# A change to a kernel

A Trainium2 kernel in raw Bass. Each change is traced through the code before it is run; then its result is given, and at the end why.

## The inputs

From the reference program:

~~~python
D_MODEL = 1024
BATCH = 1
SEQ = 512
DEPTH = 2
N_MIXERS = 2
N_HEADS = 8
QK_NOPE_DIM = 128
QK_ROPE_DIM = 64
V_HEAD_DIM = 128
Q_LORA_RANK = 512
KV_LORA_RANK = 256
ROPE_THETA = 10000.0
Q_BLOCK = 128
POOL_WINDOWS = (2, 4, 8, 16)
N_POOL_GROUPS = len(POOL_WINDOWS)
POOL_GROUP_DIM = D_MODEL // N_POOL_GROUPS
D_FF_DENSE = 2688
N_EXPERTS = 8
TOP_K = 2
D_FF_EXPERT = 1344
MOE_BLOCK = 256
RMS_EPS = 1e-6
N_MLA_LAYERS = (DEPTH + 1) // 2
N_POOL_LAYERS = DEPTH // 2
kernel_name = "hybrid_mla_pool_moe_decoder"
_drawn_inputs = setup_inputs
def setup_inputs(seed: int = 0) -> dict:
    key = jax.random.key(seed)
    ks = iter(jax.random.split(key, 32))
    def w(shape, fan_in):
        return jax.random.normal(next(ks), shape, jnp.float32) * (fan_in ** -0.5)
    def gain(shape):
        return 1.0 + 0.05 * jax.random.normal(next(ks), shape, jnp.float32)
    LA, LB = N_MLA_LAYERS, N_POOL_LAYERS
    x = jax.random.normal(next(ks), (BATCH, SEQ, D_MODEL), jnp.float32)
    positions = (jnp.arange(SEQ, dtype=jnp.int32)[None, :]
                 + jax.random.randint(next(ks), (BATCH, 1), 0, 1024, dtype=jnp.int32))
    return {
        "x": x,
        "positions": positions,
        "attn_norm": gain((DEPTH, D_MODEL)),
        "ffn_norm": gain((DEPTH, D_MODEL)),
        "mla_w_down": w((LA, D_MODEL, Q_LORA_RANK + KV_LORA_RANK + QK_ROPE_DIM), D_MODEL),
        "mla_q_norm": gain((LA, Q_LORA_RANK)),
        "mla_w_uq": w((LA, Q_LORA_RANK, N_HEADS * (QK_NOPE_DIM + QK_ROPE_DIM)), Q_LORA_RANK),
        "mla_kv_norm": gain((LA, KV_LORA_RANK)),
        "mla_w_ukv": w((LA, KV_LORA_RANK, N_HEADS * (QK_NOPE_DIM + V_HEAD_DIM)), KV_LORA_RANK),
        "mla_w_o": w((LA, N_HEADS * V_HEAD_DIM, D_MODEL), N_HEADS * V_HEAD_DIM),
        "pool_w": w((LB, N_POOL_GROUPS, POOL_GROUP_DIM, POOL_GROUP_DIM), POOL_GROUP_DIM),
        "pool_scale": gain((LB, D_MODEL)),
        "ffn_w_gate": w((LA, D_MODEL, D_FF_DENSE), D_MODEL),
        "ffn_w_up": w((LA, D_MODEL, D_FF_DENSE), D_MODEL),
        "ffn_w_down": w((LA, D_FF_DENSE, D_MODEL), D_FF_DENSE),
        "moe_router": w((LB, D_MODEL, N_EXPERTS), D_MODEL),
        "moe_w_gate": w((LB, N_EXPERTS, D_MODEL, D_FF_EXPERT), D_MODEL),
        "moe_w_up": w((LB, N_EXPERTS, D_MODEL, D_FF_EXPERT), D_MODEL),
        "moe_w_down": w((LB, N_EXPERTS, D_FF_EXPERT, D_MODEL), D_FF_EXPERT),
        "final_norm": gain((D_MODEL,)),
    }
def setup_inputs(seed=0):
    import zlib
    import numpy as np
    out = dict(_drawn_inputs(seed))
    spreads = {}
    factors = {'mla_q_norm': 2.741}
    for name, (base, spread) in spreads.items():
        noise = np.random.default_rng([zlib.crc32(name.encode()), seed]).standard_normal(out[name].shape)
        drawn = base * np.exp(spread * noise) if base else spread * noise
        out[name] = __import__('jax').numpy.asarray(drawn.astype(out[name].dtype))
    for name, factor in factors.items():
        out[name] = (out[name] * factor).astype(out[name].dtype)
    return out
~~~

## The kernel

This version passes the check below. Parts that the changes do not touch are left out, as marked.

~~~python
from contextlib import ExitStack
import concourse.bass as bass
import numpy as np
from concourse import mybir
F32 = mybir.dt.float32
F32R = mybir.dt.float32r
BF16 = mybir.dt.bfloat16
I32 = mybir.dt.int32
ACT = mybir.ActivationFunctionType
ALU = mybir.AluOpType
AX = mybir.AxisListType
P = 128
# ... lines 13 to 18 left out
ROPE = 64
VD = 128
QR = 512
KVR = 256
DOWN = QR + KVR + ROPE
# ... lines 24 to 28 left out
FE = 1344
FEF = FE // P
FTAIL = FE - FEF * P
# ... lines 32 to 38 left out
C = 144
CH = C // 2
NARROW = 128
JMAX = E + 2 * S // (C + 1) + 1
# ... lines 43 to 45 left out
YPIECES = 2 * (FI - 2)
YZERO = -(-(JMAX - E) * C // YPIECES)
# ... lines 48 to 52 left out
NU = 18
RAWS = 9
HIS = 6
# ... lines 56 to 61 left out
UNIT = 1024
# ... lines 63 to 65 left out
class plan_weights:
    def __init__(self):
        self.at = {}
# ... lines 69 to 82 left out
        for _ in range(3):
            for _ in range((FEF - 2) // 2):
                add("step", (None,) * 6, range(6))
            add("tail", (None,) * 8, (0, 1, 6, 7, 2, 3, 4, 5), twice=(1,))
        last, uses, seen = {}, [0] * STAGES, {}
# ... lines 88 to 92 left out
        for place, times in seen.items():
# ... lines 94 to 98 left out
            if place[0] == "tail":
# ... lines 100 to 113 left out
def trunk(nc, a, out):
    plan = plan_weights()
    with ExitStack() as ctx:
        base = {}
        def sb(name, shape, dt=F32):
            t = ctx.enter_context(nc.sbuf_tensor(name, shape, dt))
            base[name] = nc.sbuf_base - 4 * int(np.prod(shape[1:]))
            return t
        def over(name, shape, host, at=0, dt=F32R):
            return nc.alloc_sbuf_tensor_at(name, shape, dt, offset=base[host] + 4 * at)
        def sem(name):
            return ctx.enter_context(nc.semaphore(name))
        bank = [ctx.enter_context(nc.psum_tensor(f"bank{b}", [P, 512], F32)) for b in range(8)]
        w_hi = sb("w_hi", [P, SLOTS, UNIT], F32R)
        w_lo = sb("w_lo", [P, SLOTS, UNIT], F32R)
        stage_own = sb("stage_own", [P, STAGES_OWN, UNIT])
        big_hi = sb("big_hi", [P, 8 * S], F32R)
        big_lo = sb("big_lo", [P, 8 * S], F32R)
        act_hi_mem = sb("act_hi_mem", [P, 6 * S], F32R)
        act_lo_mem = sb("act_lo_mem", [P, 6 * S], F32R)
        h = sb("h", [P, T, D])
        scratch = sb("scratch", [P, 9216])
        cos_t = sb("cos_t", [P, T, ROPE])
        sin_t = sb("sin_t", [P, T, ROPE])
        ident = sb("ident", [P, P])
        ident_b = sb("ident_b", [P, P], BF16)
        causal = sb("causal", [P, P], BF16)
        ones_b = sb("ones_b", [P, P], BF16)
        before_b = sb("before_b", [P, P], BF16)
        zeros = sb("zeros", [P, P])
        band = sb("band", [P, 4, P + WMAX])
        band0 = sb("band0", [P, 4, WMAX])
        krT = sb("krT", [P, S])
        qr_now = sb("qr_now", [P, S])
        router = sb("router", [P, KD, E])
        eps_t = sb("eps_t", [P, 1])
        warm = sb("warm", [P, 1])
        sumsq = sb("sumsq", [P, 24])
        rms = sb("rms", [P, 24])
        neg_max = sb("neg_max", [P, 8])
        row_sum = sb("row_sum", [P, 8])
        row_inv = sb("row_inv", [P, 8])
        picked = sb("picked", [P, T, E], BF16)
        gate0 = sb("gate0", [P, T])
        gate1 = sb("gate1", [P, T])
        dest = sb("dest", [P, 2 * T], I32)
        table = sb("table", [1, 32], I32)
        from_y = sb("from_y", [P, 2 * T], I32)
        gate_y = sb("gate_y", [P, 2 * T])
        spare_b = sb("spare_b", [P, T], BF16)
        slot_vals = sb("slot_vals", [P, T, 8])
        slot_info = sb("slot_info", [P, 8])
        slot_at = sb("slot_at", [P, 4], I32)
        posi = sb("posi", [P, T], I32)
        iota_e = sb("iota_e", [P, E])
        iota_j = sb("iota_j", [1, NJ])
        qn_hi, qn_lo, kn_hi, kn_lo = (over(name, [P, 2, S], "h", 2 * S * n)
                                      for n, name in enumerate(("qn_hi", "qn_lo", "kn_hi", "kn_lo")))
        q2 = over("q2", [P, 2, S], "big_hi", 6 * S)
        rotated = [over(f"rotated{t}", [P, H, 2, ROPE], "scratch", at) for t, at in enumerate((0, 1024, 3072, 4096))]
        kr_hi = over("kr_hi", [P, S], "krT")
        kr_lo = over("kr_lo", [P, S], "qr_now")
        raw_home = [("w_lo", 2 * UNIT * n) for n in range(4)] + [("big_lo", 2 * UNIT * n) for n in range(2)] + [
            ("stage_own", 2 * UNIT * n) for n in (1, 2, 0)]
        hi_home = [("w_hi", 2 * UNIT * n) for n in range(4)] + [("big_hi", 2 * UNIT * n) for n in range(2)]
        u_raw = [over(f"u_raw{n}", [P, 2 * UNIT], host, at, F32) for n, (host, at) in enumerate(raw_home)]
        u_lo = [over(f"u_lo{n}", [P, 2 * UNIT], host, at) for n, (host, at) in enumerate(raw_home)]
        u_hi = [over(f"u_hi{n}", [P, 2 * UNIT], host, at) for n, (host, at) in enumerate(hi_home)]
        nx_hi = over("nx_hi", [P, KD, P], "act_hi_mem")
# ... lines 183 to 188 stand in the diff
        slot_of = over("slot_of", [P, T, P], "act_hi_mem", 2048, F32)
        late = over("late", [P, 16 * T], "act_lo_mem", 2048, F32)
        gain_last = over("gain_last", [P, D], "krT", 0, F32)
        hnT_hi, hnT_lo = (m[:, :].rearrange("p (k s) -> p k s", k=8) for m in (big_hi, big_lo))
        oT_hi, oT_lo, zT_hi, zT_lo = hnT_hi, hnT_lo, hnT_hi, hnT_lo
        cqT_hi, cqT_lo = (m[:, 0:4 * S].rearrange("p (k s) -> p k s", k=4) for m in (act_hi_mem, act_lo_mem))
        ckvT_hi, ckvT_lo = (m[:, 4 * S:6 * S].rearrange("p (k s) -> p k s", k=2) for m in (act_hi_mem, act_lo_mem))
        f_hi, f_lo = (m[:, 0:FG * S].rearrange("p (k s) -> p k s", k=FG) for m in (act_hi_mem, act_lo_mem))
        def view(at, n, k=None):
            v = scratch[:, at:at + n]
            return v if k is None else v.rearrange("p (k n) -> p k n", k=k)
        xn = view(0, T * D, T)
        zero_rows = scratch[:, 0:D]
        cn = view(5120, 1792, 2)
        krope_tmp = view(6912, 128, 2)
        gain_c = view(7040, QR + KVR)
        freq = view(5120, ROPE // 2)
        posf = view(5152, T)
        angle, turns, folded, over = (view(5184 + P * n, P, T) for n in range(4))
# ... lines 208 to 243 left out
        def n_landings(u, n):
            s, at = u % RAWS, u % NU
            each = n_dmas(s) + n_dmas(s + RAWS)
            return (n + u // NU) * (16 * each) + 16 * (n_dmas(s) + (n_dmas(at) if at >= RAWS else 0))
        def n_size(u):
            at = u % NU
            if at == NU - 1:
                return FTAIL, UNIT
# ... lines 252 to 355 left out
        n_landed = [sem(f"n_landed{s}") for s in range(RAWS)]
        n_hi = sem("n_hi")
        n_lo = sem("n_lo")
        n_used = sem("n_used")
        n_silu = sem("n_silu")
        n_prod = sem("n_prod")
        n_turned = sem("n_turned")
        n_act_hi = sem("n_act_hi")
# ... lines 364 to 397 left out
        def _(sp):
            def load(name, j, pieces, i=0, job=0):
                back = plan.back(name, j)
                if name in ("step", "tail"):
# ... lines 402 to 413 left out
            def rows(name, k):
# ... lines 415 to 417 left out
            for k in range(4):
                rows("down", k)
            x_in(1)
            for k in range(4, 6):
                rows("down", k)
            x_in(2)
            x_in(3)
            for k in range(6, 8):
                rows("down", k)
# ... lines 427 to 434 left out
            for k in range(8):
                rows("wo", k)
# ... lines 437 to 460 left out
            def expert_job(job, final=False):
# ... lines 462 to 479 left out
                load("tail", 0, lambda st: [(st, down_rows((FEF - 2) * P))], 0, job)
                load("tail", 1, lambda st: [(cols(st, 8, P)[:, :, q * FTAIL:(q + 1) * FTAIL],
                                             expert_cols(w, e, FEF, FTAIL)) for q, w in enumerate((m_gate, m_up))], 0, job)
                sp.wait_ge(scattered, 16 * 2 * T)
                sp.wait_ge(xT_done, 1)
                load("tail", 2, lambda st: [(st, down_rows((FEF - 1) * P))], 0, job)
                load("tail", 3, lambda st: [(st[0:FTAIL, :], down_rows(FEF * P, FTAIL))], 0, job)
                if not final:
                    for j, (w, f) in enumerate(((m_gate, 0), (m_up, 0), (m_gate, 1), (m_up, 1))):
                        load("tail", 4 + j, lambda st: [(cols(st, 8, P), expert_cols(w, e_next, f))], 0, job)
# ... lines 490 to 494 left out
            def unit(u, e, n):
                at = u % NU
                if 6 <= u < RAWS:
                    name, j, i = (("step", 3, 3), ("step", 5, 3), ("tail", 1, 0))[u - 6]
                    sp.wait_ge(expert_used, plan.unit(name, j, i, before_last) + (1 + AHEAD - plan.split))
                sp.wait_ge(n_used, n * NU + (u + 1))
                raw, sem_ = u_raw[u % RAWS], n_landed[u % RAWS]
                for f in range(3):
# ... lines 503 to 509 left out
                    elif at == NU - 1 and f == 2:
                        sp.dma_start(raw[0:FTAIL, 0:D], m_down[bass.ds(e, 1), FEF * P:FE, :].rearrange("o p n -> p (o n)")
# ... lines 512 to 521 left out
            for u in range(RAWS):
                unit(u, e_first, 0)
            with sp.Fori(0, narrow) as n:
# ... lines 525 to 527 left out
                for u in range(RAWS, NU + RAWS):
# ... lines 529 to 531 left out
            for u in range(RAWS, NU):
                unit(u, e, narrow)
            for t in range(T):
                sp.wait_ge(out_ready, t + 1)
                sp.dma_start(out[0, t * P:(t + 1) * P, :], h[:, t, :]).then_inc(out_stored, 16)
            sp.wait_ge(out_stored, 16 * T)
        @block.gpsimd
        def _(pool):
            steps = [0]
            def link(ins):
                steps[0] += 1
                ins.then_inc(pool_step, 1)
                pool.wait_ge(pool_step, steps[0])
            g = nc.gpsimd
            g.memset(eps_t[:, :], EPS).then_inc(eps_ready, 1)
            g.memset(ident[:, :], 0.0)
            link(g.memset(ident_b[:, :], 0.0))
            for m in (ident, ident_b):
                last = g.affine_select(out=m[:, :], in_=m[:, :], compare_op=ALU.not_equal, fill=1.0, base=0,
                                       pattern=[[-1, P]], channel_multiplier=1)
            last.then_inc(consts_ready, 1)
            g.memset(causal[:, :], 0.0)
            g.memset(zeros[:, :], 0.0)
            g.memset(ones_b[:, :], 1.0)
            link(g.memset(before_b[:, :], 1.0))
            g.affine_select(out=causal[:, :], in_=causal[:, :], compare_op=ALU.is_ge, fill=NEG, base=0,
                            pattern=[[-1, P]], channel_multiplier=1)
            g.affine_select(out=before_b[:, :], in_=before_b[:, :], compare_op=ALU.is_ge, fill=0.0, base=-1,
                            pattern=[[1, P]], channel_multiplier=-1).then_inc(consts_ready, 1)
            pool.dma_start(gain_c[:, 0:QR], a["mla_q_norm"].partition_broadcast(P).rearrange("p o d -> p (o d)")
                           ).then_inc(gainc_landed, 16)
            pool.dma_start(gain_c[:, QR:], a["mla_kv_norm"].partition_broadcast(P).rearrange("p o d -> p (o d)")
                           ).then_inc(gainc_landed, 16)
            pool.dma_start(router[:, :, :], a["moe_router"][0].rearrange("(k p) e -> p k e", p=P),
                           allow_slow_non_contiguous=True).then_inc(router_landed, 16)
            g.iota(iota_e[:, :], [[1, E]], base=0, channel_multiplier=0, allow_small_or_imprecise_dtypes=True
                   ).then_inc(iotas_ready, 1)
            g.iota(slot_vals[:, :, :], [[P, T], [0, 8]], base=0, channel_multiplier=1, allow_small_or_imprecise_dtypes=True
                   ).then_inc(iotas_ready, 1)
            g.iota(iota_j[:, :], [[1, NJ]], base=0, channel_multiplier=0, allow_small_or_imprecise_dtypes=True
                   ).then_inc(iotas_ready, 1)
            for n, w in enumerate(WINDOWS):
                g.memset(band[:, n, :], 1.0 / w)
# ... lines 575 to 581 left out
            for n, w in enumerate(WINDOWS):
# ... lines 583 to 587 left out
                link(g.tensor_tensor(band[:, n, 0:P], band[:, n, 0:P], ident[:, :], ALU.subtract))
                link(g.tensor_tensor(band0[:, n, :], band0[:, n, :], ident[:, 0:WMAX], ALU.subtract))
# ... lines 590 to 605 left out
            for i in range(FI):
# ... lines 607 to 613 left out
                if i < E - 1:
                    at = (i + 1) * C + P if i else (E - 1) * C
                    rows = min(C - P if i else P, JMAX * C - YPIECES * YZERO - at)
                    pool.dma_start(ybuf[at:at + rows, :], zero_rows[0:rows, :]).then_inc(zero_stored, 16)
# ... lines 618 to 684 left out
        def _(act):
# ... lines 686 to 691 left out
            def split(name, j, i=0, job=0, n=UNIT, parts=P):
                st, sl = plan.stage(name, j), plan.slot(name, j, i)
                act.wait_ge(landed[st], plan.landed(name, j, i, job))
                s.copy(w_hi[0:parts, sl, 0:n], stage(st)[0:parts, 0:n]).then_inc(weight_hi, 1)
# ... lines 696 to 698 left out
            def norm_hi(q, t, banks=(0, 1)):
                act.wait_ge(xnT_done, q + 1)
                for b in range(2):
                    last = s.copy(hnT_hi[:, 4 * b:4 * b + 4, t * P:(t + 1) * P],
# ... lines 703 to 724 left out
            def c_hi(t):
                act.wait_ge(cT_done, t + 1)
                tok = slice(t * P, (t + 1) * P)
                s.copy(cqT_hi[:, :, tok], bank[2][:, :].rearrange("p (k n) -> p k n", k=4))
                s.copy(kr_hi[:, tok], bank[3][:, 2 * P:3 * P])
                s.copy(ckvT_hi[:, :, tok], bank[3][:, 0:2 * P].rearrange("p (k n) -> p k n", k=2)).then_inc(cT_hi, 1)
# ... lines 731 to 760 left out
            def k_out(pair, hd):
                act.wait_ge(k_done, 2 * pair + (hd + 1))
                s.copy(kn_hi[:, hd, :], bank[5][:, :]).then_inc(k_hi, 1)
            def q2_out(pair, hd):
                act.wait_ge(q2_done, 2 * pair + (hd + 1))
                s.copy(q2[:, hd, :], bank[4][:, :]).then_inc(q2_ready, 1)
# ... lines 767 to 785 left out
            def attention(pair, more, between):
# ... lines 787 to 794 left out
                def turned(hd):
                    act.wait_ge(pT_done, pair * 2 + hd + 1)
                    s.copy(probsT[:, 0:512], bank[0][:, :])
                    s.copy(probsT[:, 896:1280], bank[2][:, 0:384]).then_inc(pT_act, 1)
                def head_out(hd):
                    act.wait_ge(pv_done, pair * 2 + hd + 1)
                    s.copy(oT_hi[:, bass.ds(pair * 2 + hd, 1), :], bank[3][:, :].unsqueeze(1)).then_inc(o_hi, 1)
# ... lines 802 to 848 left out
            def ffn_act(i, j):
# ... lines 850 to 852 left out
                s.copy(f_hi[:, j, :], f_act[:, j % 2, :]).then_inc(act_hi, 1)
# ... lines 854 to 872 left out
            for d in range(KD):
                act.wait_ge(z_done, d + 1)
                s.copy(zT_hi[:, d, :], bank[d][:, :]).then_inc(z_hi, 1)
            def rows_T(t):
                act.wait_ge(xnT_done, 2 * T + t + 1)
                s.copy(xnT[t % 2][:, 0:4, :], bank[6][:, :].rearrange("p (k n) -> p k n", k=4)).then_inc(xnT_hi, 1)
# ... lines 879 to 890 left out
            def unit_hi(u, n):
                rows, size = n_size(u)
                act.wait_ge(n_landed[u % RAWS], n_landings(u, n))
                act.wait_ge(n_used, n * NU + (u + RAWS - HIS + 1))
                s.copy(u_hi[u % HIS][0:rows, 0:size], u_raw[u % RAWS][0:rows, 0:size]).then_inc(n_hi, 1)
            def expert_job(job, final=False):
# ... lines 897 to 907 left out
                s.activation(e_silu[0:FTAIL, 0, :], bank[0][0:FTAIL, 0:C], ACT.Silu)
                s.copy(e_up[0:FTAIL, :], bank[0][FTAIL:P, 0:C]).then_inc(silu_ready, 1)
                if final:
                    act.wait_ge(xT_done, job + 2)
                    for b, k0, k1 in ((1, 0, 3), (7, 3, 6), (3, 6, 8)):
                        last = s.copy(nx_hi[:, k0:k1, :],
# ... lines 914 to 918 left out
                for b, k0, k1 in ((4, 0, 3), (5, 3, 6), (6, 6, 8)):
                    last = s.copy(yT[:, k0:k1, :], bank[b][:, 0:(k1 - k0) * C].rearrange("p (k n) -> p k n", n=C))
# ... lines 921 to 925 left out
                for b in range(2):
                    last = s.copy(yn[:, 0, b * 512:b * 512 + 512], bank[4 + b][0:CH, :])
                last.then_inc(n_y_left if final else y_ready, 1)
            with act.Fori(0, before_last) as job:
                expert_job(job)
            expert_job(before_last, final=True)
            unit_hi(3, 0)
            unit_hi(4, 0)
            act.dma_start(gain_last[:, :], gains["final"].partition_broadcast(P).rearrange("p o d -> p (o d)")
                          ).then_inc(final_landed, 16)
            narrow = act.value_load(table[0:1, NJ + 2:NJ + 3], min_val=1, max_val=JMAX)
            def narrow_job(n, final=False):
                used = n * NU + RAWS
                def silu(f):
                    act.wait_ge(n_used, used + GU_END[f])
                    act.wait_ge(n_prod, n * 3 + (f + 1))
                    s.activation(na_silu[:, 0:NCOL[f]], bank[2 * (f % 2)][:, 0:NCOL[f]], ACT.Silu).then_inc(n_silu, 1)
                def act_hi_out(f):
                    act.wait_ge(n_turned, n * 3 + (f + 1))
# ... lines 945 to 952 stand in the diff
                for u in (9, 10):
                    unit_hi(u, n)
                act_hi_out(0)
                for u in (11, 12):
                    unit_hi(u, n)
                silu(1)
                for u in (13, 14, 15):
                    unit_hi(u, n)
                act_hi_out(1)
                for u in (16, 17):
                    unit_hi(u, n)
                if final:
                    silu(2)
                    s.activation(warm[:, 0:1], eps_t[:, 0:1], ACT.Sqrt)
                    act_hi_out(2)
                    return
                unit_hi(18, n)
                silu(2)
                act.wait_ge(n_x_turned, n + 1)
                for b in range(2):
                    last = s.copy(nx_hi[:, 4 * b:4 * b + 4, :], bank[2 + b][:, :].rearrange("p (k n) -> p k n", k=4))
# ... lines 974 to 980 left out
                s.copy(n_y[:, 0:512], bank[4][:, :]).then_inc(n_y_left, 1)
# ... lines 982 to 996 left out
        def _(pe):
            t_ = nc.tensor
            def mm3(dst, st_hi, st_lo, mv_hi, mv_lo, start, stop, check=False):
                t_.matmul(dst, st_lo, mv_hi, start=start, stop=False, skip_group_check=check)
                t_.matmul(dst, st_hi, mv_lo, start=False, stop=False, skip_group_check=check)
                return t_.matmul(dst, st_hi, mv_hi, start=False, stop=stop, skip_group_check=check)
# ... lines 1003 to 1005 left out
            def transposes(src, banks):
                for k in range(8):
                    last = t_.transpose(bank[banks[k // 4]][:, k % 4 * P:k % 4 * P + P], src[:, k * P:(k + 1) * P], ident[:, :])
# ... lines 1009 to 1017 left out
            def down(t, between=None):
# ... lines 1019 to 1022 left out
                def part(k, half):
                    lo, hi = ((0, QR), (QR, DOWN))[half]
                    sl = weights("down", k)
                    return mm3(bank[b + half][:, 0:hi - lo], hnT_hi[:, k, tok(t)], hnT_lo[:, k, tok(t)],
                               w_hi[:, sl, lo:hi], w_lo[:, sl, lo:hi], k == 0, k == KD - 1)
                for k in range(KD):
                    if k == 6 and between:
                        between()
                    for half in range(2):
                        last = part(k, half)
# ... lines 1033 to 1036 left out
            def latents_T(t):
# ... lines 1038 to 1040 left out
                for k in range(7):
                    last = t_.transpose(bank[2 + k // 4][:, k % 4 * P:k % 4 * P + P], cn[:, t % 2, k * P:(k + 1) * P],
                                        ident[:, :])
# ... lines 1044 to 1062 left out
            def q2_T(pair, hd):
                pe.wait_ge(q_lo, 2 * pair + hd + 1)
                for t in range(T):
                    both = rotated[t][:, pair * 2 + hd].rearrange("p two n -> p (two n)").bitcast(F32)
                    last = t_.transpose(bank[4][:, tok(t)], both, ident[:, :])
# ... lines 1068 to 1116 left out
            def attention(pair, filler):
                def scores(hd):
                    pe.wait_ge(k_lo, pair * 2 + hd + 1)
                    pe.wait_ge(q2_ready, pair * 2 + hd + 1)
                    for qb in range(T):
# ... lines 1122 to 1126 left out
                        for kr in (kr_lo, kr_hi):
                            t_.matmul(dst[:, 0:n], q2[:, hd, tok(qb)], kr[:, 0:n], start=False, stop=False)
                        t_.matmul(dst[:, tok(qb)], ident_b[:, :], causal[:, :], start=False, stop=True
                                  ).then_inc(scores_done, 1)
                def turn(hd):
                    for qb in range(T):
                        pe.wait_ge(probs_ready, pair * 8 + 4 * hd + qb + 1)
                        at = qb * (qb + 1) // 2 * P
                        for kb in range(qb + 1):
                            col = (qb - kb) * P + (256 if kb == 3 else 0)
                            last = t_.transpose(bank[min(kb, 2)][:, col:col + P],
                                                probs[:, hd, at + kb * P:at + kb * P + P], ident[:, :])
                    last.then_inc(pT_done, 1)
                def head_out(hd):
# ... lines 1141 to 1143 left out
                    for kb, at in enumerate((0, 512, 896, 1152)):
                        last = t_.matmul(bank[3][:, kb * P:S], v_nat[:, kb, hd * VD:(hd + 1) * VD],
# ... lines 1146 to 1170 left out
            def wo_part(t, k):
                sl = weights("wo", k)
                for half in range(2):
                    at = slice(512 * half, 512 * half + 512)
                    last = mm3(bank[4 + 2 * (t % 2) + half][:, :], oT_hi[:, k, tok(t)], oT_lo[:, k, tok(t)],
# ... lines 1176 to 1207 left out
            def first_tile():
                for lo, hi in ((0, S - P), (S - P, S)):
                    if lo:
                        pe.wait_ge(xnT_lo, 2 * T)
                    for q in range(2):
                        sl = weights("ffn", q)
                        if lo == 0:
# ... lines 1215 to 1218 left out
                        for k in range(KD):
                            last = mm3(bank[q][:, lo:hi], w_hi[:, sl, k * P:(k + 1) * P], w_lo[:, sl, k * P:(k + 1) * P],
                                       hnT_hi[:, k, lo:hi], hnT_lo[:, k, lo:hi], k == 0 and lo == 0, k == KD - 1 and hi == S,
                                       check=True)
                return last
            def ffn(i, first=False):
# ... lines 1225 to 1235 left out
                def down_tile(t, j, half):
                    at = slice(512 * half, 512 * half + 512)
# ... lines 1238 to 1256 left out
            for t, d in [(t, d) for half in range(2) for t in range(2) for d in range(4 * half, 4 * half + 4)] + [
# ... lines 1258 to 1264 left out
                last = t_.matmul(bank[d][:, t * P:t * P + n], xn[:, t, d * P:(d + 1) * P], bands,
# ... lines 1266 to 1284 left out
            def logits(t):
                pe.wait_ge(xnT_hi, 2 * T + t + 1)
                pe.wait_ge(xnT_lo, 2 * T + t + 1)
                for k in range(KD):
                    last = t_.matmul(bank[2][0:E, tok(t)], router[:, k, :], xnT[t % 2][:, k, :], start=k == 0, stop=k == KD - 1)
# ... lines 1290 to 1308 left out
            for t in range(T):
                last = t_.transpose(bank[2][:, t * E:(t + 1) * E], logitsT[:, tok(t)], ident[0:E, 0:E])
            last.then_inc(logits_done, 1)
            pe.wait_ge(chosen, 1)
            for t in range(T):
                for c in range(t + 1):
                    last = t_.matmul(bank[5][:, t * E:(t + 1) * E], (before_b if c == t else ones_b)[:, :], picked[:, c, :],
                                     start=c == 0, stop=c == t)
            for c in range(T):
                last = t_.matmul(bank[5][:, T * E:(T + 1) * E], ones_b[:, :], picked[:, c, :], start=c == 0, stop=c == T - 1)
            last.then_inc(rank_done, 1)
            x_banks = ((1, 0), (7, 3), (3, 6))
            def first_x():
                pe.wait_ge(sel_ready, 1)
                for k in range(KD):
                    b, k0 = x_banks[k // 3]
                    at = (k - k0) * C
                    for t in range(T):
                        last = t_.matmul(bank[b][:, at:at + C], xn[:, t, k * P:(k + 1) * P], chosen_x[:, t, :],
                                         start=t == 0, stop=t == T - 1)
                last.then_inc(xT_done, 1)
            def x_T(at):
                pe.wait_ge(xg_landed, at * 16 - 16)
                for k in range(KD):
                    b, k0 = x_banks[k // 3]
                    for q in range(2):
                        col = (k - k0) * C + q * CH
                        last = t_.transpose(bank[b][:, col:col + CH], xg[:, q, k * P:(k + 1) * P], ident[0:CH, 0:CH])
# ... lines 1337 to 1341 left out
            def columns(dst, w, n=C):
                for k in range(KD):
                    last = t_.matmul(dst[:, 0:n], w[:, k * P:(k + 1) * P], xT[:, k, 0:n], start=k == 0, stop=k == KD - 1)
# ... lines 1345 to 1348 left out
            def down_tile(name, j, par, prod, i, job, n, first=False, final=False):
                pe.wait_ge(prod_ready, prod)
                w = landed_unit(name, j, i, job)
                parts = FTAIL if final else P
                for k in range(KD):
                    col = k % 3 * C
                    last = t_.matmul(bank[4 + k // 3][:, col:col + n], w[0:parts, k * P:(k + 1) * P], e_act[0:parts, par, 0:n],
# ... lines 1356 to 1358 left out
            pe.sem_inc(n_used, RAWS)
            first_x()
            pe.wait_ge(spare_ready, 1)
            for t in range(T):
                for c in range(t + 1):
                    t_.matmul(bank[5][:, t:t + 1], (before_b if c == t else ones_b)[:, :], spare_b[:, c:c + 1],
                              start=c == 0, stop=c == t)
            for c in range(T):
                last = t_.matmul(bank[5][:, T:T + 1], ones_b[:, :], spare_b[:, c:c + 1], start=c == 0, stop=c == T - 1)
# ... lines 1368 to 1374 left out
            def expert_job(job, final=False):
# ... lines 1376 to 1391 left out
                down_tile("tail", 0, 0, acts + FEF - 1, 0, job, n)
                columns(bank[0], landed_unit("tail", 1, 0, job), n)
                pe.wait_ge(prod_ready, acts + FEF)
                x_T(job + 2)
                down_tile("tail", 2, 1, acts + FEF, 0, job, n)
                down_tile("tail", 3, 0, acts + MACTS, 0, job, n, final=True)
                if not final:
                    pe.wait_ge(xT_ready, job + 2)
                    columns(bank[0], landed_unit("tail", 4, 0, job), n)
                    for q in range(2):
                        landed_unit("tail", 6 + q, 0, job)
                else:
                    pe.wait_ge(slots_ready, 1)
                    for t in range(T):
                        last = t_.matmul(bank[2][:, 0:6], slot_of[:, t, :], slot_vals[:, t, 0:6], start=t == 0, stop=t == T - 1)
# ... lines 1407 to 1409 left out
                for q in range(2):
                    for k in range(KD):
                        last = t_.transpose(bank[4 + 2 * q + k // 4][0:CH, k % 4 * P:k % 4 * P + P], yT[:, k, q * CH:(q + 1) * CH],
                                            ident[:, :])
                last.then_inc(y_nat_done, 1)
                if not final:
                    columns(bank[1], landed_unit("tail", 5, 0, job), n)
            with pe.Fori(0, before_last) as job:
                expert_job(job)
            expert_job(before_last, final=True)
            narrow = pe.value_load(table[0:1, NJ + 2:NJ + 3], min_val=1, max_val=JMAX)
            def narrow_job(n, final=False):
                def gate_and_up(f, j):
                    u, w = GU_AT[f] + j, NCOL[f]
                    pe.wait_ge(n_lo, n * NU + (u + 1))
                    hi, lo = (m[:, 0:4 * w].rearrange("p (q k n) -> p q k n", q=2, k=2) for m in (u_hi[u % HIS], u_lo[u % RAWS]))
                    for kk in range(2):
                        k = 2 * j + kk
                        for q in range(2):
                            last = mm3(bank[2 * (f % 2) + q][:, 0:w], nx_hi[:, k, :], nx_lo[:, k, :], hi[:, q, kk, :], lo[:, q, kk, :],
                                       k == 0, k == KD - 1)
                    last.then_inc(n_used, 1)
                def turn(f):
                    pe.wait_ge(n_prod, n * 3 + (f + 2))
                    if f:
# ... lines 1435 to 1444 stand in the diff
                    pe.wait_ge(n_lo, n * NU + (u + 1))
                    tail = u == NU - 1
                    rows = FTAIL if tail else P
                    for c in range(1 if tail else 2):
# ... lines 1449 to 1454 stand in the diff
                def x_turn():
                    pe.wait_ge(n_x_landed, n * 16 + 16)
                    pe.wait_ge(n_prod, n * 3 + 3)
                    for k in range(KD):
                        last = t_.transpose(bank[2 + k // 4][:, k % 4 * P:k % 4 * P + P], n_x[:, k * P:(k + 1) * P], ident[:, :])
                    last.then_inc(n_x_turned, 1)
                pe.wait_ge(n_x_lo, n + 1)
                for j in range(4):
                    gate_and_up(0, j)
                for j in range(4):
                    if j == 2:
                        turn(0)
                    gate_and_up(1, j)
                pe.wait_ge(n_act_lo, n * 3 + 1)
                pe.wait_ge(n_y_left, n + 1)
                for j in range(2):
                    down_pair(0, j)
                gate_and_up(2, 0)
# ... lines 1473 to 1489 left out
        def _(dve):
# ... lines 1491 to 1496 left out
            def split(name, j, i=0, job=0, n=UNIT, parts=P):
                st, sl = plan.stage(name, j), plan.slot(name, j, i)
                dve.wait_ge(weight_hi, plan.unit(name, j, i, job) + 1)
                v.tensor_tensor(w_lo[0:parts, sl, 0:n], stage(st)[0:parts, 0:n], w_hi[0:parts, sl, 0:n],
                                ALU.subtract).then_inc(weight_lo, 1)
# ... lines 1502 to 1511 left out
            def norm_lo(q, t, banks=(0, 1)):
                dve.wait_ge(xnT_hi, q + 1)
                for b in range(2):
                    at = (slice(None), slice(4 * b, 4 * b + 4), slice(t * P, (t + 1) * P))
                    last = v.tensor_tensor(hnT_lo[at], bank[banks[b]][:, :].rearrange("p (k n) -> p k n", k=4), hnT_hi[at],
                                           ALU.subtract)
                last.then_inc(xnT_lo, 1)
            def product(out_, tmp, q, heads, t):
                n = len(range(*t.indices(T)))
                shape = [P, n, heads, ROPE]
                half = [P, n, heads, ROPE // 2]
                v.tensor_tensor(out_, q, cos_t[:, t, :].unsqueeze(2).broadcast_to(shape), ALU.mult)
                v.tensor_tensor(tmp[..., 0:32], q[..., 32:64], sin_t[:, t, 0:32].unsqueeze(2).broadcast_to(half), ALU.mult)
                link(v.tensor_tensor(tmp[..., 32:64], q[..., 0:32], sin_t[:, t, 32:64].unsqueeze(2).broadcast_to(half),
# ... lines 1526 to 1542 left out
            def latents_lo(t):
                dve.wait_ge(cT_hi, t + 1)
                tok = slice(t * P, (t + 1) * P)
                v.tensor_tensor(cqT_lo[:, :, tok], bank[2][:, :].rearrange("p (k n) -> p k n", k=4), cqT_hi[:, :, tok],
                                ALU.subtract)
                v.tensor_tensor(kr_lo[:, tok], bank[3][:, 2 * P:3 * P], kr_hi[:, tok], ALU.subtract)
                v.tensor_tensor(ckvT_lo[:, :, tok], bank[3][:, 0:2 * P].rearrange("p (k n) -> p k n", k=2),
                                ckvT_hi[:, :, tok], ALU.subtract).then_inc(cT_lo, 1)
# ... lines 1551 to 1556 left out
            link(v.tensor_scalar(turns, turns, ROUND, None, ALU.subtract))
# ... lines 1558 to 1560 left out
            link(v.tensor_scalar(over, angle, np.pi / 2, 2 * np.pi, ALU.is_gt, ALU.mult))
            link(v.scalar_tensor_tensor(folded, angle, np.pi / 2, over, ALU.add, ALU.subtract))
            v.tensor_scalar(trig_arg[:, 0], angle, PI_IN, -PI_IN, ALU.min, ALU.max)
            v.tensor_scalar(trig_arg[:, 1], folded, PI_IN, -PI_IN, ALU.min, ALU.max)
            link(v.tensor_scalar(over, angle, -1.0, None, ALU.mult))
            v.tensor_scalar(trig_arg[:, 2], over, PI_IN, -PI_IN, ALU.min, ALU.max).then_inc(trig_ready, 1)
# ... lines 1567 to 1596 left out
            def rotate_lo(t):
                dve.wait_ge(rope_hi, t + 1)
                v.scalar_tensor_tensor(rotated[t][:, :, 1, :], turned[t % 2].rearrange("p (h n) -> p h n", h=H), SCALE,
                                       rotated[t][:, :, 0, :], ALU.mult, ALU.subtract).then_inc(rope_ready, 1)
            def q_out(pair, hd):
                dve.wait_ge(q_hi, 2 * pair + (hd + 1))
                v.scalar_tensor_tensor(qn_lo[:, hd, :], bank[4][:, :], SCALE, qn_hi[:, hd, :], ALU.mult, ALU.subtract
                                       ).then_inc(q_lo, 1)
            def k_out(pair, hd):
                dve.wait_ge(k_hi, 2 * pair + (hd + 1))
                v.tensor_tensor(kn_lo[:, hd, :], bank[5][:, :], kn_hi[:, hd, :], ALU.subtract).then_inc(k_lo, 1)
# ... lines 1608 to 1635 left out
            def attention(pair, more, between):
# ... lines 1637 to 1659 left out
                def head_out(hd):
                    dve.wait_ge(o_hi, pair * 2 + hd + 1)
                    at = bass.ds(pair * 2 + hd, 1)
                    v.tensor_tensor(oT_lo[:, at, :], bank[3][:, :].unsqueeze(1), oT_hi[:, at, :],
                                    ALU.subtract).then_inc(o_lo, 1)
# ... lines 1665 to 1693 left out
            def add_attention(t):
# ... lines 1695 to 1699 left out
                for half in range(2):
                    at = slice(512 * half, 512 * half + 512)
                    last = v.tensor_tensor(h[:, t, at], bank[4 + 2 * (t % 2) + half][:, :], h[:, t, at], ALU.add)
# ... lines 1703 to 1715 left out
            def ffn_act(i, j):
# ... lines 1717 to 1721 left out
                v.tensor_tensor(f_lo[:, j, :], f_act[:, j % 2, :], f_hi[:, j, :], ALU.subtract).then_inc(act_lo, 1)
# ... lines 1723 to 1729 left out
            def ffn(i, following, scaling=None, final=False):
# ... lines 1731 to 1737 left out
                for half in range(2):
                    following(half)
                    at = slice(512 * half, 512 * half + 512)
                    for t in range(T):
                        dve.wait_ge(ffn_done, i * 8 + 4 * half + t + 1)
                        v.tensor_tensor(h[:, t, at], bank[4 + t][:, :], h[:, t, at], ALU.add).then_inc(h_ffn, 1)
                        if final and half and t:
                            norm_rows(2 * T + t - 1, t - 1)
            with dve.Fori(0, FI - 1) as i:
                ffn(i, lambda half: [split("ffn", 2 * half + j, i + 1) for j in range(2)])
            ffn(FI - 1, lambda half: split("pool", half), pool_scale, final=True)
            norm_rows(3 * T - 1, T - 1)
            for d in range(KD):
                dve.wait_ge(z_hi, d + 1)
                v.tensor_tensor(zT_lo[:, d, :], bank[d][:, :], zT_hi[:, d, :], ALU.subtract).then_inc(z_lo, 1)
# ... lines 1753 to 1755 left out
            def add_mix(t):
                dve.wait_ge(mix_done, t + 1)
                for half in range(2):
                    at = slice(512 * half, 512 * half + 512)
                    last = v.tensor_tensor(h[:, t, at], bank[(0, 2, 4, 0)[t] + half][:, :], h[:, t, at], ALU.add)
# ... lines 1761 to 1804 left out
            link(v.tensor_tensor(gate1[:, :], best[2], best[0], ALU.subtract))
# ... lines 1806 to 1826 left out
            link(v.tensor_tensor(runs[:, E:], start_of, runs[:, 0:E], ALU.subtract))
# ... lines 1828 to 1831 left out
            link(v.tensor_tensor(starts, ends, runs, ALU.subtract))
            link(v.tensor_tensor(start_of, starts[:, 0:E], starts[:, E:], ALU.subtract))
# ... lines 1834 to 1849 left out
            v.scalar_tensor_tensor(row[:, NJ + 2:NJ + 3], row[:, 0:1], -1.0, ends[0:1, E - 1:E], ALU.add, ALU.subtract)
# ... lines 1851 to 1862 left out
            link(v.tensor_scalar(rel, place_f, base_of, None, ALU.subtract))
# ... lines 1864 to 1882 left out
            link(v.tensor_tensor(moved, near[:, T:2 * T], near[:, 0:T], ALU.subtract))
# ... lines 1884 to 1886 left out
            link(v.tensor_tensor(own, first_in, gate1[:, :], ALU.mult))
            v.tensor_tensor(slot_vals[:, :, 3], own, gate_y[:, 0:T], ALU.add)
            v.tensor_tensor(slot_vals[:, :, 4], gate_y[:, T:2 * T], first_out, ALU.mult)
            v.tensor_tensor(other, second_in, gate1[:, :], ALU.mult)
            link(v.tensor_tensor(slot, first_in, gate0[:, :], ALU.mult))
            v.tensor_tensor(slot_vals[:, :, 5], slot, other, ALU.add)
            link(v.tensor_tensor(rel, rel, in_last, ALU.mult))
            link(v.tensor_tensor(at_last, rel[:, 0:T], rel[:, T:2 * T], ALU.add))
            dve.wait_ge(spare_ranked, 1)
            link(v.tensor_scalar(full, bank[5][:, T:T + 1], -1.0, float(S), ALU.mult, ALU.add))
            link(v.tensor_scalar(slot, bank[5][:, 0:T], full, None, ALU.add))
            link(v.tensor_tensor(slot, slot, spare, ALU.mult))
            link(v.tensor_tensor(slot, slot, at_last, ALU.add))
            for t in range(T):
                last = v.tensor_scalar(slot_of[:, t, :], iota_c[:, 0:P], slot[:, t:t + 1], None, ALU.is_equal)
            last.then_inc(slots_ready, 1)
            before_last = dve.value_load(table[0:1, NJ + 3:NJ + 4], min_val=1, max_val=JMAX - 1)
# ... lines 1904 to 1911 stand in the diff
                    v.tensor_tensor(e_act[:, par, :], e_silu[:, par, :], bank[2 * par + 1][:, 0:C], ALU.mult
                                    ).then_inc(prod_ready, 1)
                with dve.Fori(0, FEF // 2) as i:
                    for q in range(2):
                        product(i * 2 + q, q)
                dve.wait_ge(silu_ready, job * MACTS + (FT + MACTS))
                v.tensor_tensor(e_act[0:FTAIL, 0, :], e_silu[0:FTAIL, 0, :], e_up[0:FTAIL, :], ALU.mult
                                ).then_inc(prod_ready, 1)
                if final:
                    dve.wait_ge(n_x_hi, 1)
                    for b, k0, k1 in ((1, 0, 3), (7, 3, 6), (3, 6, 8)):
                        last = v.tensor_tensor(nx_lo[:, k0:k1, :],
                                               bank[b][:, 0:(k1 - k0) * C].rearrange("p (k n) -> p k n", n=C)[:, :, 0:P],
                                               nx_hi[:, k0:k1, :], ALU.subtract)
                    last.then_inc(n_x_lo, 1)
                    unit_lo(0, 0)
                    unit_lo(1, 0)
# ... lines 1929 to 1941 left out
            dve.sem_inc(n_prod, 1)
            expert_job(before_last, final=True)
            unit_lo(2, 0)
            unit_lo(3, 0)
            narrow = dve.value_load(table[0:1, NJ + 2:NJ + 3], min_val=1, max_val=JMAX)
            def add_y(t):
                dve.wait_ge(y_gathered[t], 32)
                for k in range(2):
                    add = v.scalar_tensor_tensor(h[:, t, :], y_in[:, (2 * t + k) % 6, :], gate_y[:, k * T + t:k * T + t + 1],
                                                 h[:, t, :], ALU.mult, ALU.add)
                    if k == 0:
                        link(add)
                    else:
                        add.then_inc(h_final, 1)
            def add_slots():
                dve.wait_ge(slot_landed, 48)
                for n, rows in enumerate((slot_a, slot_b)):
                    link(v.scalar_tensor_tensor(slot_h, rows, slot_info[:, n:n + 1], slot_h, ALU.mult, ALU.add))
            def narrow_job(n, final=False):
                def product(f):
                    dve.wait_ge(n_silu, n * 3 + (f + 1))
# ... lines 1963 to 1969 stand in the diff
                        v.tensor_tensor(na_lo[f][:, :, :], bank[6][:, :].rearrange("p (c n) -> p c n", c=4), na_hi[f][:, :, :],
                                        ALU.subtract).then_inc(n_act_lo, 1)
# ... lines 1972 to 1978 stand in the diff
                product(0)
                for u in (8, 9):
                    unit_lo(u, n)
                act_lo_out(0)
                for u in (10, 11):
                    unit_lo(u, n)
                product(1)
                if final:
                    for t in range(T):
                        unit_lo(12 + t, n)
                        if t == 2:
                            act_lo_out(1)
                        add_y(t)
                    unit_lo(16, n)
                    unit_lo(17, n)
                    product(2)
                    add_slots()
                    act_lo_out(2)
# ... lines 1997 to 2004 left out
                for b in range(2):
                    last = v.tensor_tensor(nx_lo[:, 4 * b:4 * b + 4, :], bank[2 + b][:, :].rearrange("p (k n) -> p k n", k=4),
                                           nx_hi[:, 4 * b:4 * b + 4, :], ALU.subtract)
# ... lines 2008 to 2012 left out
                dve.wait_ge(n_used, n * NU + (RAWS + NU))
# ... lines 2014 to 2026 left out
            dve.wait_ge(n_used, narrow * NU + (RAWS + NU))
            for half in range(2):
                at = slice(512 * half, 512 * half + 512)
                v.scalar_tensor_tensor(slot_y[:, at], bank[4 + half][:, :], slot_info[:, 2:3], slot_h[:, at], ALU.mult, ALU.add
# ... lines 2031 to 2051 left out
~~~

## The check

Each version is built for the chip and then run in the instruction-level simulator with its race detector on. The run must end, and the outputs must be finite and agree with the reference within bounds. A version can fail by a data race, a semaphore race, a deadlock, NaN or inf, wrong values, a read of memory that it has not written, or a refusal by the build. The simulator fills memory that was never written with NaN and refuses most reads of bytes that still belong to an earlier tile.

## Change 1, to the kernel above

~~~diff
--- before.py
+++ after.py
@@ -183,6 +183,7 @@
         nx_lo = over("nx_lo", [P, KD, P], "act_lo_mem")
         na_hi = [over(f"na_hi{n}", [P, 4, P], "act_hi_mem", 1024 + 512 * n) for n in range(2)]
         na_lo = [over(f"na_lo{n}", [P, 4, P], "act_lo_mem", 1024 + 512 * n) for n in range(2)]
+        na_edge_lo = over("na_edge_lo", [P, P], "zeros")
         na_silu = over("na_silu", [P, 512], "act_hi_mem", 2048, F32)
         na_nat = over("na_nat", [P, 512], "act_hi_mem", 2560, F32)
         n_y = over("n_y", [P, D], "act_lo_mem", 2048, F32)
@@ -945,8 +946,7 @@
                     if f < 2:
                         s.copy(na_hi[f][:, :, :], bank[6][:, :].rearrange("p (c n) -> p c n", c=4)).then_inc(n_act_hi, 1)
                     else:
-                        s.copy(na_hi[0][:, 0:2, :], bank[6][:, 0:2 * P].rearrange("p (c n) -> p c n", c=2))
-                        s.copy(na_hi[0][0:FTAIL, 2, :], bank[6][0:FTAIL, 2 * P:3 * P]).then_inc(n_act_hi, 1)
+                        s.copy(na_hi[0][:, 0:3, :], bank[6][:, 0:3 * P].rearrange("p (c n) -> p c n", c=3)).then_inc(n_act_hi, 1)
                 for u in (5, 6, 7, 8):
                     unit_hi(u, n)
                 silu(0)
@@ -1435,10 +1435,8 @@
                         pe.wait_ge(n_act_lo, n * 3 + f)
                     else:
                         pe.wait_ge(n_y_right, n + 1)
-                    for c in range(4 if f < 2 else 2):
+                    for c in range(4 if f < 2 else 3):
                         last = t_.transpose(bank[6][:, c * P:(c + 1) * P], na_nat[:, c * P:(c + 1) * P], ident[:, :])
-                    if f == 2:
-                        last = t_.transpose(bank[6][0:FTAIL, 2 * P:3 * P], na_nat[:, 2 * P:2 * P + FTAIL], ident[:, :])
                     last.then_inc(n_turned, 1)
                 def down_pair(f, j):
                     u = DN_AT[f] + j
@@ -1449,6 +1447,10 @@
                         hi, lo = (m[f % 2][0:rows, 2 * j + c, :] for m in (na_hi, na_lo))
                         for half in range(2):
                             at = slice(c * D + 512 * half, c * D + 512 * half + 512)
+                            if tail:
+                                t_.matmul(bank[4 + half][:, :], na_edge_lo[:, :], u_hi[u % HIS][:, at], start=False, stop=False)
+                                last = t_.matmul(bank[4 + half][:, :], na_hi[0][:, 2, :], u_hi[u % HIS][:, at], start=False, stop=True)
+                                continue
                             last = mm3(bank[4 + half][:, :], hi, lo, u_hi[u % HIS][0:rows, at], u_lo[u % RAWS][0:rows, at],
                                        f == 0 and j == 0 and c == 0, tail)
                     last.then_inc(n_used, 1)
@@ -1904,8 +1906,8 @@
             def unit_lo(u, n):
                 rows, size = n_size(u)
                 dve.wait_ge(n_hi, n * NU + (u + 1))
-                v.tensor_tensor(u_lo[u % RAWS][0:rows, 0:size], u_raw[u % RAWS][0:rows, 0:size], u_hi[u % HIS][0:rows, 0:size],
-                                ALU.subtract).then_inc(n_lo, 1)
+                lo = u_hi[u % HIS][FTAIL:2 * FTAIL, 0:size] if rows == FTAIL else u_lo[u % RAWS][0:rows, 0:size]
+                v.tensor_tensor(lo, u_raw[u % RAWS][0:rows, 0:size], u_hi[u % HIS][0:rows, 0:size], ALU.subtract).then_inc(n_lo, 1)
             def expert_job(job, final=False):
                 def product(f, par):
                     dve.wait_ge(silu_ready, job * MACTS + f + (FT + 1))
@@ -1963,7 +1965,10 @@
                     w = NCOL[f]
                     if f:
                         dve.wait_ge(n_turned, n * 3 + f)
-                    v.tensor_tensor(na_nat[:, 0:w], na_silu[:, 0:w], bank[2 * (f % 2) + 1][:, 0:w], ALU.mult).then_inc(n_prod, 1)
+                    up = bank[2 * (f % 2) + 1]
+                    if f == 2:
+                        v.tensor_tensor(na_nat[:, w:w + FTAIL], na_silu[:, w - FTAIL:w], up[:, w - FTAIL:w], ALU.mult)
+                    v.tensor_tensor(na_nat[:, 0:w], na_silu[:, 0:w], up[:, 0:w], ALU.mult).then_inc(n_prod, 1)
                 def act_lo_out(f):
                     dve.wait_ge(n_act_hi, n * 3 + (f + 1))
                     if f < 2:
@@ -1972,7 +1977,7 @@
                     else:
                         v.tensor_tensor(na_lo[0][:, 0:2, :], bank[6][:, 0:2 * P].rearrange("p (c n) -> p c n", c=2),
                                         na_hi[0][:, 0:2, :], ALU.subtract)
-                        v.tensor_tensor(na_lo[0][0:FTAIL, 2, :], bank[6][0:FTAIL, 2 * P:3 * P], na_hi[0][0:FTAIL, 2, :],
+                        v.tensor_tensor(na_edge_lo[0:FTAIL, :], bank[6][0:FTAIL, 2 * P:3 * P], na_hi[0][0:FTAIL, 2, :],
                                         ALU.subtract).then_inc(n_act_lo, 1)
                 for u in (4, 5, 6, 7):
                     unit_lo(u, n)
~~~

### Trace

1. The diff, hunk by hunk.
 - Names: `na_edge_lo`, [P, P] F32R, laid over `zeros`.
 - ACT `act_hi_out(2)`: one copy of `bank[6][:, 0:3*P]` into `na_hi[0][:, 0:3, :]`; one `n_act_hi` increment stays.
 - PE `turn(2)`: three full transposes into bank 6 replace two full and one of 64 rows; one `n_turned` increment.
 - PE `down_pair` tail: two K=128 matmuls per half replace `mm3` on 64 rows; banks 4 and 5.
 - DVE `unit_lo`: for the tail unit the low part goes to `u_hi[...][FTAIL:2*FTAIL]`.
 - DVE `product(2)`: an added product into `na_nat[:, w:w+FTAIL]`.
 - DVE `act_lo_out(2)`: the last subtract writes `na_edge_lo[0:FTAIL]`.

2. Constants. FE = 1344, so FEF = 10 and FTAIL = 1344 - 1280 = 64, hence 2*FTAIL = 128 = P. The old transpose of `na_nat[:, 256:320]` and 1344 - 2*512 both give `NCOL[2]` = 320. The tail is unit 17: `17 % HIS` = 5, `17 % RAWS` = 8, and `n_size` gives (64, 1024). Only this unit has rows == 64.

3. Alias. Does `over` still name the function at the new line? It is rebound only later, at `angle, turns, folded, over = ...`, so the call is good. `zeros` is F32 [P, P], so `base["zeros"]` subtracts the right 512 bytes, and `na_edge_lo` fills exactly that. The other overlays do not reach it: `gain_last` covers 1024 words, being `krT` and `qr_now`, which come after the bands. No SBUF is added.

4. Arithmetic. `product(2)` puts columns 256:320 of the activation again at 320:384, so chunk 2 transposes to rows 0:64 = a and rows 64:128 = a. `na_hi[0][:, 2, :]` holds a_hi twice. `u_hi[5]` holds w_hi in rows 0:64 and w_lo in rows 64:128. The second matmul gives a_hi·w_hi + a_hi·w_lo. The first gives a_lo·w_hi plus rows 64:128 of `zeros` times w_lo. These are the three terms of `mm3`, provided that those rows still hold zero.

5. Who writes rows 64:128 of `na_edge_lo`? Only `g.memset(zeros[:, :], 0.0)`; DVE writes rows 0:64. The memset precedes the `before_b` affine_select that increments `consts_ready`, on a queue the Trainium skill's GPSIMD page describes with a caveat: one Q7 core may run ahead of another, but the semaphore completes only when all eight have. Each core takes its own shares in turn, so that second increment covers the memset. PE already needs `causal`, `ones_b` and `before_b` from the same batch. Its wait is in left-out lines, but those matmuls stand long before the narrow jobs. Zero is the same bit pattern in F32 and F32R. Whether the builder asks for an F32R-typed producer is not shown by any printed line.

6. Could another user of `zeros` meet the new DVE write? No printed line reads it after the memset; `zero_rows` is scratch. Any readers would be in omitted lines, and that point stays unproven rather than faulty.

7. `u_hi[5]` rows 64:128, write after read. The earlier reader is unit 11. ACT's `unit_hi(17, n)` waits for `n_used` ≥ 18n + 17 + 9 - 6 + 1 = 18n + 21. With the initial 9, that means 12 units are used, 0 to 11. DVE then waits for `n_hi` ≥ 18n + 18, which follows that copy. For n = 0 the same sums give 21 and 18. The next writer, unit 23, waits for 18n + 27, which is unit 17 used. PE waits for `n_lo` ≥ 18n + 18 before reading, so both halves are present and ordered.

8. `u_raw[8]` is now only read by the tail subtract. The refill waits on `n_used`, which PE raises after `n_lo`, so the DMA cannot overtake that read.

9. Is the DVE operand legal? Inputs `u_raw` and `u_hi` both start at partition 0, so the two-SBUF-input quadrant hazard on the Trainium skill's VectorE page is absent. The output starts at partition 64 with 64 partitions; that page models an output in another quadrant as merely held. Input and output rows of `u_hi[5]` are disjoint.

10. `product(2)`: the added op reads `na_silu[:, 256:320]`, inside silu(2)'s 320 columns, and bank 1 columns 256:320, which `gate_and_up(2, j)` writes. One PSUM input each. Both ops stand after the wait `n_turned` ≥ 3n + 2, so turn(1) has finished reading `na_nat`. The increment is on the second op; VectorE is strict FIFO, so it covers the first. Column 384 is within 512.

11. `turn(2)` reads columns 0:384, all written, and fills 128 rows of three bank-6 blocks. ACT's wider copy finds them written. Its old na_hi readers on PE were matmuls of `down_pair(0, j)`, issued before turn(2); matmuls complete in program order.

12. Tail loop: c = 0, so `at` is 0:512 then 512:1024, one bank each. start=False continues the group opened at f = 0, and stop=True closes it. `last` is set on both trips before `continue`, so `last.then_inc(n_used, 1)` fires once. `na_edge_lo`'s next write in job n+1 waits for `n_act_hi` 3n + 6, hence that job's turn(2), which follows this tail on PE. The wait for `n_act_lo` before the f = 2 pairs is left out; the increment still sits on the last subtract. `na_lo[0][:, 2, :]` is no longer read by the tail.

13. Weighing: counts, slots and sums agree, and no certain fault was found. The riskiest access is PE's full-height read of `na_edge_lo`, whose lower half rests on `g.memset(zeros[:, :], 0.0)` staying untouched. Residual doubt lies with unseen readers of `zeros` and a builder rule on F32R producers. The forecast is a pass.

Verdict before the run: it passes the check (chance of passing: 77 in 100).

### Result

The version read memory that it had not written, or went out of bounds.

~~~text
RuntimeError: Attempt to read data for sbuf tensor na_edge_lo_90 (id: 90) accessed memory that's potentially conflicting with
  - zeros (line 119, 
~~~

## Trying a fix

The message refuses a read of `na_edge_lo` (tensor id 90) because its bytes conflict with `zeros`. Line 119 is the allocation inside `sb`; the message is cut after it. The added tail matmul reads `na_edge_lo[:, :]`, all 128 partitions. DVE writes only `na_edge_lo[0:FTAIL, :]`, rows 0:64; rows 64:128 were written only as `zeros`, by Pool's memset. The value is zero, but it belongs to the other tensor. The alias line of the change, with that full-height read, set this off. With the full-height read kept, the repair must write all 128 rows under the name that PE reads. A zero fill or a view of `zeros` would also do, but `bank[6]` and `na_hi` already hold both halves, so one subtract into `na_lo[0]` suffices and leaves `zeros` alone.

~~~diff
--- before.py
+++ after.py
@@ -184,5 +184,4 @@
         na_hi = [over(f"na_hi{n}", [P, 4, P], "act_hi_mem", 1024 + 512 * n) for n in range(2)]
         na_lo = [over(f"na_lo{n}", [P, 4, P], "act_lo_mem", 1024 + 512 * n) for n in range(2)]
-        na_edge_lo = over("na_edge_lo", [P, P], "zeros")
         na_silu = over("na_silu", [P, 512], "act_hi_mem", 2048, F32)
         na_nat = over("na_nat", [P, 512], "act_hi_mem", 2560, F32)
@@ -1449,5 +1448,5 @@
                             at = slice(c * D + 512 * half, c * D + 512 * half + 512)
                             if tail:
-                                t_.matmul(bank[4 + half][:, :], na_edge_lo[:, :], u_hi[u % HIS][:, at], start=False, stop=False)
+                                t_.matmul(bank[4 + half][:, :], na_lo[0][:, 2, :], u_hi[u % HIS][:, at], start=False, stop=False)
                                 last = t_.matmul(bank[4 + half][:, :], na_hi[0][:, 2, :], u_hi[u % HIS][:, at], start=False, stop=True)
                                 continue
@@ -1976,8 +1975,6 @@
                                         ALU.subtract).then_inc(n_act_lo, 1)
                     else:
-                        v.tensor_tensor(na_lo[0][:, 0:2, :], bank[6][:, 0:2 * P].rearrange("p (c n) -> p c n", c=2),
-                                        na_hi[0][:, 0:2, :], ALU.subtract)
-                        v.tensor_tensor(na_edge_lo[0:FTAIL, :], bank[6][0:FTAIL, 2 * P:3 * P], na_hi[0][0:FTAIL, 2, :],
-                                        ALU.subtract).then_inc(n_act_lo, 1)
+                        v.tensor_tensor(na_lo[0][:, 0:3, :], bank[6][:, 0:3 * P].rearrange("p (c n) -> p c n", c=3),
+                                        na_hi[0][:, 0:3, :], ALU.subtract).then_inc(n_act_lo, 1)
                 for u in (4, 5, 6, 7):
                     unit_lo(u, n)
~~~

DVE now writes all of `na_lo[0][:, 0:3, :]` after ACT's full copy, with the same single `n_act_lo` increment, and PE reads that name. Rows 64:128 repeat the low part, so the sum gains a_lo·w_lo, a term of the exact product and very small. Space does not grow, and `zeros` is no longer overwritten. The doubt left is a hidden second fault, perhaps in the partition-shifted write of `u_hi` or in a left-out wait. A pass is likely. Chance of passing: 87 in 100.

The patched version passed the check.

The pass confirms that writing the low part of all 128 rows under the name PE reads removes the refusal, and that the added a_lo·w_lo term stays within the bounds; the patched version was not run on a chip. The patch cures the fault with one subtract and the same count. It gives up the overlay on `zeros` and the zero-padded lower half, but keeps the full-height tail matmuls.

## Why change 1 failed

The check's own rule decides: most reads under the new name of bytes that still belong to an earlier tile, because nothing has written them under the new name, are refused, and the tail matmul's read is one of them. Before the change the tail read `na_lo[0][0:FTAIL, 2, :]`, the rows DVE wrote under that name.

On a chip the bytes would be plain zeros, since 0.0 has one bit pattern in both types and no printed line rewrites those rows. The code points to the checker alone objecting; not run.

The trace in hindsight. Step 5 went wrong. It named the fact that decides the case, "Only `g.memset(zeros[:, :], 0.0)`; DVE writes rows 0:64", then closed on order and on "Zero is the same bit pattern in F32 and F32R". It never asked under which name the rows were written, though the check states that rule before the run.

Step 13 called this the riskiest access but weighed only whether the zeros stay untouched, unseen readers of `zeros` and a builder rule on F32R producers, not which name the bytes belong to; its forecast of a pass fell with that.

Step 3 settles the address of the overlay, not ownership. The order of memset and semaphore that step 5 weighs is not what the run refused, and the patched version no longer reads those zeros in the tail. The recounted numbers hold: 18n + 21, 18n + 27, unit 17 in `u_hi[5]` and `u_raw[8]`, columns 320:384.

To carry over. When a change lays a new name over an existing tensor to reuse its contents, check that every row the new name reads was written under that name; for most reads under this check a value left by the old name does not count, even when its bits are right.
